# A change to a kernel

A Trainium2 kernel in Tile. Each change is traced through the code before it is run; then its result is given, and at the end why.

## The inputs

From the reference program:

~~~python
D_MODEL = 1024
BATCH = 1
SEQ = 512
DEPTH = 2
CTX_LEN = 256
GRID_W = 64
A_WIDTH = 512
A_GROUPS = 4
CHUNK = 128
B_HEADS = 8
B_QK_DIM = 64
B_V_DIM = 2 * B_QK_DIM
B_WIDTH = B_HEADS * B_V_DIM
QK_COLS = 2 * B_HEADS * B_QK_DIM
Q_BLOCK = 128
ROPE_THETA = 10000.0
C_WIDTH = 512
CONV_W = 3
N_BRANCH = 3
D_FF = 2816
EPS = 1e-6
A_U = 0
A_V = A_U + A_WIDTH
B_Q = A_V + A_WIDTH
B_K = B_Q + QK_COLS
B_V = B_K + QK_COLS
C_IN = B_V + B_WIDTH
GATE = C_IN + 3 * C_WIDTH
IN_COLS = GATE + N_BRANCH * D_MODEL
kernel_name = 'hybrid_sgu_diffattn_shortconv_dit'
_drawn_inputs = setup_inputs
def setup_inputs(seed: int = 0) -> dict:
    key = jax.random.key(seed)
    ks = jax.random.split(key, 32)
    D = D_MODEL
    def nrm(k, shape, scale):
        return jax.random.normal(k, shape, jnp.float32) * scale
    return {
        'x': nrm(ks[0], (BATCH, SEQ, D), 1.0),
        'c': nrm(ks[1], (BATCH, D), 1.0),
        'ctx': nrm(ks[2], (BATCH, CTX_LEN, D), 1.0),
        'c_ctx': nrm(ks[3], (D,), 1.0),
        'ada_w': nrm(ks[4], (DEPTH, D, 6 * D), 0.5 * D ** -0.5),
        'ada_b': nrm(ks[5], (DEPTH, 6 * D), 0.02),
        'norm1_g': 1.0 + nrm(ks[6], (DEPTH, D), 0.02),
        'norm2_g': 1.0 + nrm(ks[7], (DEPTH, D), 0.02),
        'w_in': nrm(ks[8], (DEPTH, D, IN_COLS), D ** -0.5),
        'sgu_ln_g': 1.0 + nrm(ks[9], (DEPTH, A_WIDTH), 0.02),
        'sgu_w': nrm(ks[10], (DEPTH, A_GROUPS, CHUNK, CHUNK), CHUNK ** -0.5),
        'sgu_b': 1.0 + nrm(ks[11], (DEPTH, A_GROUPS, CHUNK), 0.02),
        'q_norm_g': 1.0 + nrm(ks[12], (DEPTH, B_QK_DIM), 0.02),
        'k_norm_g': 1.0 + nrm(ks[13], (DEPTH, B_QK_DIM), 0.02),
        'lam_q1': nrm(ks[14], (DEPTH, B_QK_DIM), 0.1),
        'lam_k1': nrm(ks[15], (DEPTH, B_QK_DIM), 0.1),
        'lam_q2': nrm(ks[16], (DEPTH, B_QK_DIM), 0.1),
        'lam_k2': nrm(ks[17], (DEPTH, B_QK_DIM), 0.1),
        'subln_g': 1.0 + nrm(ks[18], (DEPTH, B_V_DIM), 0.02),
        'conv_w': nrm(ks[19], (DEPTH, CONV_W, C_WIDTH), CONV_W ** -0.5),
        'w_br_a': nrm(ks[20], (DEPTH, A_WIDTH, D), A_WIDTH ** -0.5),
        'w_br_b': nrm(ks[21], (DEPTH, B_WIDTH, D), B_WIDTH ** -0.5),
        'w_br_c': nrm(ks[22], (DEPTH, C_WIDTH, D), C_WIDTH ** -0.5),
        'w_out': nrm(ks[23], (DEPTH, D, D), D ** -0.5),
        'ffn_up': nrm(ks[24], (DEPTH, D, 2 * D_FF), D ** -0.5),
        'ffn_conv_w': nrm(ks[25], (DEPTH, CONV_W, 2 * D_FF), CONV_W ** -0.5),
        'ffn_conv_b': nrm(ks[26], (DEPTH, 2 * D_FF), 0.02),
        'ffn_down': nrm(ks[27], (DEPTH, D_FF, D), D_FF ** -0.5),
    }
def setup_inputs(seed=0):
    import zlib
    import numpy as np
    out = dict(_drawn_inputs(seed))
    spreads = {}
    factors = {'norm1_g': 4.613,
     'norm2_g': 17.838,
     'sgu_ln_g': 50.845,
     'sgu_b': 50.054,
     'q_norm_g': 32.15,
     'k_norm_g': 27.687,
     'lam_q1': 3.558,
     'lam_k1': 11.266,
     'lam_q2': 3.613,
     'lam_k2': 4.852,
     'subln_g': 200.0,
     'ffn_conv_b': 21.031}
    for name, (base, spread) in spreads.items():
        noise = np.random.default_rng([zlib.crc32(name.encode()), seed]).standard_normal(out[name].shape)
        drawn = base * np.exp(spread * noise) if base else spread * noise
        out[name] = __import__('jax').numpy.asarray(drawn.astype(out[name].dtype))
    for name, factor in factors.items():
        out[name] = (out[name] * factor).astype(out[name].dtype)
    return out
~~~

## The kernel

This version passes the check below. Parts that the changes do not touch are left out, as marked.

~~~python
import math
from contextlib import ExitStack
from itertools import islice
import numpy as np
import concourse.bass as bass
import concourse.tile as tile
from concourse import mybir
from concourse.masks import make_identity
F32 = mybir.dt.float32
F32R = mybir.dt.float32r
I32 = mybir.dt.int32
AF = mybir.ActivationFunctionType
ALU = mybir.AluOpType
AX = mybir.AxisListType
PSUM = bass.MemoryType.PSUM
DRAM = bass.MemoryType.DRAM
NL, NC, T, D = 512, 256, 768, 1024
# ... lines 18 to 29 left out
N_VS = 2
def weave(*gens):
    act = [[g, 0.0, float(tot)] for g, tot in gens]
    while act:
        act.sort(key=lambda e: e[1] / e[2])
        e = act[0]
        try:
            e[1] += next(e[0])
        except StopIteration:
            act.remove(e)
# ... lines 40 to 44 left out
        self.keys, self.loaded, self.split = [], 0, 0
# ... lines 46 to 50 left out
            t = self.pool.tile([128, 1024], F32, tag="wraw", bufs=self.rbufs, name="wraw")
# ... lines 52 to 78 left out
        self.nc, self.dram, self.pool, self.bufs, self.limit = nc, dram, pool, bufs, 0
# ... lines 80 to 89 left out
        self.pool, self.bufs = pool, bufs
# ... lines 91 to 97 left out
class Net:
# ... lines 99 to 102 left out
    def rsqrt(self, pool, v, n, tag):
        y = pool.tile([128, n], F32, tag=tag + "y", bufs=1, name="rsy")
        t = pool.tile([128, n], F32, tag=tag + "t", bufs=1, name="rst")
        nv = pool.tile([128, n], F32, tag=tag + "n", bufs=1, name="rsn")
        self.rsqrt_in(y, v, t, nv)
        return y
    def rsqrt_in(self, y, v, t, nv):
        nc = self.nc
        nc.vector.tensor_scalar(y.bitcast(I32), v.bitcast(I32), 1, None, ALU.logical_shift_right)
        nc.vector.tensor_scalar(y.bitcast(I32), y.bitcast(I32), -1, 0x5F3759DF, ALU.mult, ALU.add)
        nc.vector.tensor_scalar(nv, v, -0.5, None, ALU.mult)
        for _ in range(3):
            nc.vector.tensor_tensor(t, y, y, ALU.mult)
            nc.vector.tensor_tensor(t, t, nv, ALU.mult)
            nc.vector.scalar_tensor_tensor(y, t, 1.5, y, ALU.add, ALU.mult)
    def split(self, hi, lo, x):
        self.nc.scalar.copy(hi, x)
        self.nc.vector.tensor_tensor(lo, x, hi.bitcast(F32), ALU.subtract)
    def gemm(self, w, ks, xs, segs, pss, c0=0, first=True, last=True):
# ... lines 122 to 135 left out
        segs = segs or self.segs
        w = w or self.ws.take(*key)
        pss = [self.mm.tile([128, 512], F32, tag="mm", name="mm") for _ in segs]
# ... lines 139 to 151 left out
    def ada_pe(self, l, n):
        nc = self.nc
        ps = self.ad.tile([128, 512], F32, tag="ad", name="ad")
# ... lines 155 to 166 left out
        def fin():
            pt = self.ad.tile([128, 512], F32, tag="ad", name="ad")
# ... lines 169 to 173 left out
    def ada_dve(self, l, n):
# ... lines 175 to 177 left out
        for q in range(8):
# ... lines 179 to 181 left out
            for s in range(ns):
                sc = self.silu[:, q, s:s + 1]
# ... lines 184 to 190 left out
        def fin():
            pt = self.ad.tile([128, 512], F32, tag="ad", name="ad")
            for s in range(ns):
                for i in range(4):
                    nc.tensor.matmul(pt[:, 4 * s + i:4 * s + i + 1], lhsT=acc[s][:, i * 128:(i + 1) * 128],
                                     rhs=self.ones[:, 0:1], start=True, stop=True)
            self.ada_fin([pt[:, 4 * s:4 * s + 4] for s in range(ns)], l, n)
        yield fin
    def ada_chunks(self, f, lst):
        pend = None
        for l, n in lst:
            for i, r in enumerate(f(l, n)):
                if pend and i == 1:
                    pend()
                    pend = None
                if callable(r):
                    pend = r
                else:
                    yield r
        if pend:
            pend()
        yield 500
# ... lines 213 to 217 left out
    def scales_set(self, sc, l, which, c0=0, c1=8):
        g = (PC_N1, PC_N2)[which]
        for s, (a, _) in enumerate(sc):
            self.nc.vector.scalar_tensor_tensor(a[:, c0:c1], self.mod[l][s][:, 24 * which + 8 + c0:24 * which + 8 + c1],
                                                1.0, self.pc[l][:, g + c0:g + c1], ALU.add, ALU.mult)
    def sq_acc(self, pool, k, x, o, m):
# ... lines 224 to 228 left out
        else:
            s = pool.tile([128, T], F32, tag="nsq", bufs=2, name="nsq")
            nc.scalar.activation(s[:, o:o + m], x, AF.Square)
            nc.vector.tensor_tensor(self.acc[:, o:o + m], self.acc[:, o:o + m], s[:, o:o + m], ALU.add)
    def norm_stat(self, o, m):
        nc = self.nc
        nb = m // 128
        ps = self.ad.tile([128, 512], F32, tag="ad", name="st")
        for b in range(nb):
            nc.tensor.matmul(ps[:, b:b + 1], lhsT=self.acc[:, o + b * 128:o + (b + 1) * 128],
                             rhs=self.ones[:, 0:1], start=True, stop=True)
        v = self.small.tile([128, nb], F32, tag=f"nv{nb}", bufs=2, name="nv")
        nc.vector.tensor_scalar(v, ps[:, 0:nb], 1.0 / D, EPS, ALU.mult, ALU.add)
        return self.rsqrt(self.small, v, nb, f"n{nb}")
    def norm_rows(self, dst, r, m):
        nc = self.nc
        ps = self.ad.tile([128, 512], F32, tag="ad", name="st")
        for b in range(m // 128):
            nc.tensor.matmul(ps[:, b * 128:(b + 1) * 128], lhsT=r[:, b:b + 1].to_broadcast([128, 128]),
                             rhs=self.ident, start=True, stop=True)
        nc.scalar.copy(dst, ps[:, :m])
    def norm_h(self):
        self.h = []
        for k in range(8):
            hh = self.slots.tile([128, T], F32R, tag=f"H{2 * k}", name="hh")
            hl = self.slots.tile([128, T], F32R, tag=f"H{2 * k + 1}", name="hl")
            self.h.append((hh, hl))
    def norm_apply(self, tmp, sc, xs, rb, seg, cut=8):
        nc = self.nc
        o, m, s = seg
        a, b = sc[s]
        def scaled(k):
            t = tmp()[:, :m]
            nc.vector.scalar_tensor_tensor(t, xs[k], a[:, k:k + 1], rb, ALU.mult, ALU.mult)
            return t
        t = None
        for k in range(8):
# ... lines 266 to 269 left out
            nc.vector.scalar_tensor_tensor(hl, t, b[:, k:k + 1], hh.bitcast(F32), ALU.add, ALU.subtract)
            t = t1
            yield
    def halves(self, pkeys, segs, evac):
        ws, pss = [], []
        def step(k, part, which=None):
            o = part[0]
            for i, key in enumerate(pkeys):
# ... lines 278 to 283 left out
                if len(pss[i]) == j:
                    pss[i].append(self.mm.tile([128, 512], F32, tag="mm", name="mm"))
# ... lines 286 to 297 left out
    def startup(self, xp, xt, load_x, pkeys, evac):
# ... lines 299 to 304 left out
        ada = self.ada_chunks(self.ada_pe, [(0, 0), (0, 2)])
        for k in range(8):
            next(ada)
            if len(xt) < 8:
                load_x()
            next(ada)
            for o, m, _ in (pa, pb):
# ... lines 312 to 316 left out
        for _ in ada:
            pass
        self.ws.split_to(2)
        sc = self.scales(0, 0)
        self.scales_set(sc, 0, 0, 0, 4)
# ... lines 322 to 328 left out
        ga, gb = (self.norm_apply(tmp, sc, [x[:, o:o + m] for x in xt], rb[:, o:o + m], (o, m, s), 4)
                  for o, m, s in (pa, pb))
        g1 = self.ada_chunks(self.ada_dve, [(0, 1)])
        g3 = self.ada_chunks(self.ada_pe, [(0, 3)])
        next(ga)
        for k in range(4):
            for _ in range(2):
                next(g1)
                next(g3)
            if k < 3:
                next(ga)
# ... lines 340 to 342 left out
        next(g3)
        for k in range(4):
            next(gb)
        for q in (g1, g3):
            for _ in q:
                pass
        self.scales_set(sc, 0, 0, 4, 8)
        next(ga)
        for k in range(4):
            step(k, pb)
        for k in range(4, 8):
            step(k, pa)
            next(ga if k < 7 else gb)
        for k in range(4, 8):
            if k > 4:
                next(gb)
# ... lines 359 to 364 left out
    def boundary(self, pool, l, which, xt, pkeys, segs, evac, tail, xb=None, tmpb=None):
        parts = self.parts()
        (ao, am, _), (bo, bm, _) = parts
        sc = self.scales(l, which)
        self.scales_set(sc, l, which)
# ... lines 370 to 379 left out
        for i, w in enumerate(ws):
            ps = self.mm.tile([128, 512], F32, tag="mm", name="mm")
            self.gemm(w, ks, xs, [parts[0]], [ps])
            resid(m0 + i, parts[0], ps)
        for i, w in enumerate(ws):
            ps = self.mm.tile([128, 512], F32, tag="mm", name="mm")
# ... lines 386 to 395 left out
        ga = self.norm_apply(tmp, sc, xa, rb[:, ao:ao + am], parts[0])
        next(ga)
        for k in range(8):
# ... lines 399 to 402 left out
            if k < 7:
                next(ga)
# ... lines 405 to 411 left out
        gb = self.norm_apply(tmp if both else tmpb, sc, [x[:, bo:bo + bm] for x in xt] if both else xb, rbb, parts[1])
        if both:
            for k in range(8):
                next(gb)
# ... lines 416 to 420 left out
    def attn_load(self, l):
        nc = self.nc
        rl = self.slots.tile([128, T], F32, tag="A7", name="rl")
        nc.gpsimd.dma_start(rl[:, 0:RW_N], self.d["rows"][l:l + 1, :].to_broadcast([128, RW_N]))
        cs = self.slots.tile([128, T], F32, tag="B0", name="cs")[:, 0:512].rearrange("p (i b c) -> p i b c", i=2, b=4)
        nc.gpsimd.dma_start(cs, self.d["rope"])
        return rl, cs
    def attn_setup(self, l, pool, rl, cs):
        nc = self.nc
        row = rl[:, 0:RW_N]
# ... lines 431 to 433 left out
        nc.vector.tensor_scalar(row[:, RW_QG:RW_QG + 64], row[:, RW_QG:RW_QG + 64], -0.125, None, ALU.mult)
        nc.vector.tensor_scalar(row[:, RW_QS:RW_QS + 64], row[:, RW_QS:RW_QS + 64], -0.125, None, ALU.mult)
        nc.vector.tensor_copy(self.gqk, row[:, 0:128].rearrange("p (q c) -> p q c", q=2))
        for i, (tab, r0) in enumerate(((self.cosg, RW_QG), (self.sing, RW_QS))):
            for q in range(2):
                for a in range(2):
                    nc.vector.tensor_tensor(
                        tab[:, q].rearrange("p (b a) c -> p b a c", a=2)[:, :, a, :], cs[:, i],
                        row[:, r0 + 64 * q:r0 + 64 * q + 64].unsqueeze(1).to_broadcast([128, 4, 64]), ALU.mult)
        lt = rl[:, 512:640].rearrange("p (i c) -> p i c", i=2)
        lam = row[:, RW_LAM:RW_LAM + 256].rearrange("p (i s c) -> p i s c", i=2, s=2)
        nc.vector.tensor_tensor(lt, lam[:, :, 0, :], lam[:, :, 1, :], ALU.mult)
        ls = pool.tile([128, 2], F32, tag="ls", name="ls")
        nc.vector.tensor_reduce(ls, lt, AX.X, ALU.add)
# ... lines 448 to 450 left out
        nc.vector.tensor_scalar(self.neglam, ls[:, 1:2], ls[:, 0:1], -lam_init, ALU.subtract, ALU.add)
    def qk_proj(self, l, h, pool, st):
# ... lines 453 to 455 left out
        zs = pool.tile([128, 2, 6, 128], F32, tag="zs", bufs=1, name="zs")
        ss = pool.tile([128, 3, 8], F32, tag="ss", bufs=1, name="ss")
        def stats(c):
            q0 = 0 if l == 0 or c < 2 else 1
            sq = pool.tile([128, 2, 256], F32, tag="rt", bufs=2, name="sq")
            nc.scalar.activation(sq[:, q0:], zs[:, q0:, 2 * c:2 * c + 2, :].rearrange("p q b c -> p q (b c)"), AF.Square)
            nc.vector.tensor_reduce(ss[:, c, 4 * q0:], sq[:, q0:].rearrange("p q (s c) -> p (q s) c", c=64), AX.X, ALU.add)
        for b in range(6 if l == 0 else 4):
            ps = self.mm.tile([128, 512], F32, tag="mm", name="mm")
# ... lines 465 to 476 left out
            nc.scalar.copy(zs[:, :, b, :], ps[:, :256].rearrange("p (q c) -> p q c", q=2))
            if b % 2:
                stats(b // 2)
            yield 1300
        if l == 1:
            ps = self.mm.tile([128, 512], F32, tag="mm", name="mm")
# ... lines 483 to 487 left out
                nc.tensor.matmul(ps[:, :256], lhsT=hi[:, c:c + 128], rhs=hl[:, 512:768], start=False, stop=False)
                nc.tensor.matmul(ps[:, :256], lhsT=lo[:, c:c + 128], rhs=hh[:, 512:768], start=False, stop=(k == 7))
                if k == 3:
                    yield 1300
# ... lines 492 to 504 stand in the diff
        ssf = st["ss"].rearrange("p c s -> p (c s)")
        if l == 1:
            nc.vector.memset(ssf[:, 16:20], 1.0)
        nc.vector.tensor_scalar(ssf, ssf, 1.0 / QD, EPS, ALU.mult, ALU.add)
        st["r"] = self.rsqrt(pool, ssf, 24, "qk")
    def qk_rope(self, l, c, pool, st):
        nc = self.nc
        q0 = 0 if l == 0 or c < 2 else 1
        nq = 2 - q0
        zn = st["zs"][:, q0:, 2 * c:2 * c + 2, :].rearrange("p q b (a e) -> p q (b a) e", a=2)
        rr = st["r"][:, 8 * c + 4 * q0:8 * c + 8].rearrange("p (q s) -> p q s", q=nq)
        nc.vector.tensor_tensor(zn, zn, rr.unsqueeze(3).to_broadcast([128, nq, 4, 64]), ALU.mult)
        yt = pool.tile([128, 2, 4, 64], F32, tag="ry", bufs=2, name="ry")
        y = yt[:, q0:]
        if c < 2:
            t2 = pool.tile([128, 2, 4, 64], F32, tag="rt", bufs=2, name="rt")
            cg, sg = self.cosg[:, :, 4 * c:4 * c + 4, :], self.sing[:, :, 4 * c:4 * c + 4, :]
            nc.vector.tensor_tensor(t2[:, :, :, 0:32], zn[:, :, :, 32:64], sg[:, :, :, 0:32], ALU.mult)
            nc.vector.tensor_tensor(t2[:, :, :, 32:64], zn[:, :, :, 0:32], sg[:, :, :, 32:64], ALU.mult)
            nc.vector.tensor_tensor(y, zn, cg, ALU.mult)
            nc.vector.tensor_tensor(y, y, t2, ALU.add)
        else:
            nc.vector.tensor_tensor(y, zn, self.gqk[:, q0:].unsqueeze(2).to_broadcast([128, nq, 4, 64]), ALU.mult)
        return yt, q0
    def qk_hl(self, yt, q0, pool):
        nc = self.nc
        qs = None
        if q0 == 0:
            qs = pool.tile([128, 4, 192], F32R, tag="qs", bufs=2, name="qs")
            nc.scalar.copy(qs.rearrange("p s (v e) -> p s v e", v=3)[:, :, 0::2, :],
                           yt[:, 0].unsqueeze(2).to_broadcast([128, 4, 2, 64]))
            nc.vector.tensor_tensor(qs[:, :, 64:128], yt[:, 0], qs[:, :, 0:64].bitcast(F32), ALU.subtract)
        ks = pool.tile([128, 4, 128], F32R, tag="ks", bufs=2, name="ks")
        nc.scalar.copy(ks[:, :, 0:64], yt[:, 1])
        nc.vector.tensor_tensor(ks[:, :, 64:128], yt[:, 1], ks[:, :, 0:64].bitcast(F32), ALU.subtract)
        return qs, ks
    def qk_tr(self, l, h, pool, st):
        nc = self.nc
        qT = pool.tile([128, 2, 2, T], F32R, tag="qT", bufs=1, name="qT")
        kT = [self.slots.tile([128, T], F32R, tag=f"B{1 + a}", name="kT") for a in range(2)]
        yield 500
        for c in range(3):
            qs, ks = st.pop(("rope", c))
            t0 = c * 256
            for v in range(3):
                if v < 2 and c == 2 and l == 1:
                    continue
                pt = self.mm.tile([128, 512], F32R, tag="mm", name="mmT")
                for a in range(2):
                    for b in range(2):
                        src = qs[:, 2 * b + a, 64 * v:64 * v + 128] if v < 2 else ks[:, 2 * b + a, :]
                        nc.tensor.transpose(pt[:, (2 * a + b) * 128:(2 * a + b + 1) * 128], src, self.identr)
                pf = pt.bitcast(F32)
                if v < 2:
                    nc.scalar.copy(qT[:, v, :, t0:t0 + 256], pf.rearrange("p (a t) -> p a t", a=2))
                else:
                    for a in range(2):
                        nc.scalar.copy(kT[a][:, t0:t0 + 256], pf[:, 256 * a:256 * a + 256])
                    if c == 0:
                        y2 = self.qk_rope(l, 2, pool, st)
                    if c == 1:
                        st["rope", 2] = self.qk_hl(*y2, pool)
                yield 600
        st["q"], st["k"] = qT, kT
    def v_proj(self, l, h, pool, st):
        nc = self.nc
        w = self.ws.take("v", l, h)
        zv = self.slots.tile([128, T], F32, tag="B0", name="zv")
        for o, m, _ in ((0, 512, 0), (512, 256, 1)):
            ps = self.mm.tile([128, 512], F32, tag="mm", name="mm")
            for q in range(4):
# ... lines 576 to 580 left out
            nc.scalar.copy(zv[:, o:o + m], ps[:, :m])
            yield 2.6 * m
        st["zv"] = zv
    def v_tr(self, l, h, pool, st):
# ... lines 585 to 589 left out
        for b0, nb in ((0, 4), (4, 2)):
            pt = self.mm.tile([128, 512], F32, tag="mm", name="mmT")
            for b in range(nb):
                nc.tensor.transpose(pt[:, b * 128:(b + 1) * 128], zv[:, (b0 + b) * 128:(b0 + b + 1) * 128], self.ident)
            pv = pt[:, :nb * 128].rearrange("p (b e) -> p b e", b=nb)
            nc.scalar.copy(vh[:, b0:b0 + nb, :], pv)
            nc.vector.tensor_tensor(vl[:, b0:b0 + nb, :], pv, vh[:, b0:b0 + nb, :].bitcast(F32), ALU.subtract)
            yield 430
    def c_first(self, key, pss, segs):
        _, l, b, i = key
        nc = self.nc
        if b == 1:
            self.cp[i] = self.slots.tile([128, T], F32, tag=("A4", "A5")[i], name="cp")
        for (o, m, _), ps in zip(segs, pss):
            p = self.cp[i][:, o:o + m]
            if b == 1:
                nc.scalar.copy(p, ps[:, :m])
            else:
                nc.vector.tensor_tensor(p, p, ps[:, :m], ALU.mult)
    def c_fill(self, l, pool, scr):
        nc = self.nc
        segs = self.segs
        n = sum(s[1] for s in segs)
        pc = self.pc[l]
        def half(b, i, evac, kind="c", mid=None):
            w = self.ws.take(kind, l, b, i) if kind == "c" else self.ws.take(kind, l, i)
            for o, m, _ in segs:
                ps = self.mm.tile([128, 512], F32, tag="mm", name="mm")
# ... lines 618 to 626 left out
        def mul(dst):
            def f(o, m, ps):
                nc.vector.tensor_tensor(dst[:, o:o + m], dst[:, o:o + m], ps[:, :m], ALU.mult)
            return f
        ps = self.cp
        def first(i):
            ps[i] = self.slots.tile([128, T], F32, tag="B7", name="cp")
            return half(1, i, lambda o, m, q: nc.scalar.copy(ps[i][:, o:o + m], q[:, :m]))
# ... lines 635 to 645 left out
        for i in range(N_VS):
            v = self.slots.tile([128, T], F32, tag=("B0", "B7")[i], name="vg")
            self.vg.append(v)
            yield half(0, i, lambda o, m, q: nc.scalar.copy(v[:, o:o + m], q[:, :m]), "vs")
    def scores(self, pool, st, t0, k0, nk):
# ... lines 651 to 666 left out
        for a in range(2):
            if nk > 256:
                nc.vector.tensor_reduce(mn[:, a:a + 1], ss[a], AX.X, ALU.min)
            if self.np % 3 < 2:
                pa = self.slots.tile([128, T], F32, tag=f"B{3 + 2 * (self.np % 3) + a}", name="pa")
# ... lines 672 to 678 left out
    def combine(self, p, sm, nk):
# ... lines 680 to 683 left out
        nc.vector.tensor_scalar(p[0][:, :nk], p[0][:, :nk], rc[:, 0:1], None, ALU.mult)
        nc.vector.tensor_tensor(c1, rc[:, 1:2], self.neglam, ALU.mult)
        nc.vector.scalar_tensor_tensor(p[1][:, :nk], p[1][:, :nk], c1, p[0][:, :nk], ALU.mult, ALU.add)
        return p[1]
    def to_at(self, st, a, nk, j, pool):
# ... lines 689 to 692 left out
        for b0 in range(0, nk // 128, 4):
            nb = min(4, nk // 128 - b0)
            pt = self.mm.tile([128, 512], F32, tag="mm", name="mmT")
            for b in range(nb):
                nc.tensor.transpose(pt[:, b * 128:(b + 1) * 128], a[:, (b0 + b) * 128:(b0 + b + 1) * 128], self.ident)
            pv = pt[:, :nb * 128].rearrange("p (b e) -> p b e", b=nb)
            dh = st["ah"][:, b0:b0 + nb, j * 128:j * 128 + 128]
            dl = st["al"][:, b0:b0 + nb, j * 128:j * 128 + 128]
            nc.scalar.copy(dh, pv)
            nc.vector.tensor_tensor(dl, pv, dh.bitcast(F32), ALU.subtract)
    def av(self, st, kt0, nkt, yb, t0):
        nc = self.nc
        po = self.mm.tile([128, 512], F32, tag="mm", name="mmT")
# ... lines 706 to 710 left out
        nc.scalar.copy(yb[:, t0:t0 + 256], po[:, :256])
    def attn(self, l, h, pool, st):
        yb = self.slots.tile([128, T], F32, tag=f"A{h}", name="yb")
        self.yb[h] = yb
        seq = [(0, 0, T), (128, 0, T), (256, 0, T), (384, 0, T)]
        if l == 0:
            seq += [(512, 512, NC), (640, 512, NC)]
        n = len(seq)
        sc, am = {}, {}
        for i in range(n + 4):
            if i >= 4 and (i - 4) % 2:
                tt, kk, nn = seq[i - 4]
                self.av(st, kk // 128, nn // 128, yb, tt - 128)
                yield 1000
            if 0 <= i - 3 < n:
                self.to_at(st, am.pop(i - 3), seq[i - 3][2], (i - 3) % 2, pool)
                yield 700
            if i < n:
                sc[i] = self.scores(pool, st, *seq[i])
            if 0 <= i - 1 < n:
                am[i - 1] = self.combine(*sc.pop(i - 1))
            yield 1300
    def subln(self, l, pool):
        nc = self.nc
        segs = self.segs
        nb = sum(s[1] for s in segs) // 128
        n = nb * 128
        sq = {}
        zsel = pool.tile([128, T], F32R, tag="yk", name="zsel")
        nc.vector.memset(zsel.bitcast(F32)[:, 0:256], 0.0)
        nc.vector.memset(zsel.bitcast(F32)[:, 127:128], 1.0)
        def square(h):
            q = self.slots.tile([128, T], F32, tag=("B6", "B1")[h % 2], name="ssq")
            nc.scalar.activation(q[:, :n], self.yb[h][:, :n], AF.Square)
            hi = pool.tile([128, T], F32R, tag="yk", name="sqh")
            lo = pool.tile([128, T], F32R, tag="yk", name="sql")
            self.split(hi[:, :n], lo[:, :n], q[:, :n])
# ... lines 748 to 751 left out
        pss = [self.ad.tile([128, 512], F32, tag="ad", name="ssum") for _ in segs]
        for h in range(8):
            if h < 5:
                square(h + 3)
            for i, w in enumerate(sq.pop(h)):
                for (o, m, _), ps in zip(segs, pss):
# ... lines 758 to 760 left out
        v = pool.tile([128, T], F32, tag="yk", name="srs")
        for (o, m, _), ps in zip(segs, pss):
            nc.vector.tensor_scalar(v[0:8, o:o + m], ps[0:8, :m], 1.0 / VD, EPS, ALU.mult, ALU.add)
        yield 1500
        pt = self.ad.tile([128, 512], F32, tag="ad", name="ssum")
# ... lines 766 to 793 stand in the diff
            s = src[:, o:o + m] if srcs is None else srcs[i][:, :m]
            if bias is None:
                nc.scalar.activation(dst[:, o:o + m], s, AF.Identity, scale=w[1])
            else:
                nc.scalar.activation(dst[:, o:o + m], s, AF.Identity, scale=w[1], bias=bias)
            nc.vector.scalar_tensor_tensor(dst[:, o + 1:o + m], s[:, :m - 1], w[0], dst[:, o + 1:o + m],
                                           ALU.mult, ALU.add)
            nc.vector.scalar_tensor_tensor(dst[:, o:o + m - 1], s[:, 1:], w[2], dst[:, o:o + m - 1],
                                           ALU.mult, ALU.add)
    def load_c(self, l, pool, scr):
        n = sum(s[1] for s in self.segs)
        self.yc = []
        cl = []
        for i in range(4):
            c = self.slots.tile([128, T], F32, tag=f"B{i}", name="cl")
            self.nc.gpsimd.dma_start(c[:, :n], scr[i][:, :n])
            cl.append(c)
        yield 1000
        for i in range(4):
            c = cl[i]
            yh = pool.tile([128, T], F32R, tag="yk", name="yh")
            yl = pool.tile([128, T], F32R, tag="yk", name="yl")
            self.split(yh[:, :n], yl[:, :n], c[:, :n])
            self.yc.append((yh, yl))
            yield 1000
    def branch_a(self, l, pool):
        nc = self.nc
        segs = self.segs
        n = sum(s[1] for s in segs)
        nb = n // 128
        pc = self.pc[l]
        wst = pool.tile([128, 4, 128], F32, tag="wst", name="wst")
        nc.gpsimd.dma_start(wst, self.d["wst"][l])
        bb = pool.tile([128, 4, 128], F32, tag="bb", name="bb")
        nc.gpsimd.dma_start(bb, self.d["sgub"][l:l + 1].to_broadcast([128, 4, 128]))
# ... lines 829 to 831 left out
        for i in range(N_VS, 4):
            pv = self.fm(("vs", l, i))
            v = self.slots.tile([128, T], F32, tag=f"B{i}", name="vg")
            for (o, m, _), ps in zip(segs, pv):
# ... lines 836 to 842 left out
        def ugate(g):
            pu = self.fm(("u", l, g))
            u = self.slots.tile([128, T], F32, tag=("B4", "B5")[g % 2], name="ug")
            for (o, m, _), ps in zip(segs, pu):
# ... lines 847 to 850 left out
        for b in range(nb):
            pt = self.mm.tile([128, 512], F32, tag="mm", name="mm")
            for i in range(4):
                nc.tensor.transpose(pt[:, i * 128:(i + 1) * 128], vg[i][:, b * 128:(b + 1) * 128], self.ident)
            nc.scalar.copy(vt[:, b, :], pt)
# ... lines 856 to 858 left out
        ve = pool.tile([128, nb], F32, tag="ve", name="ve")
        nc.vector.tensor_scalar(ve, mv[:, 0:nb, 1], EPS, None, ALU.add)
        r = self.rsqrt(pool, ve, nb, "ln")
        for b in range(nb):
            nc.vector.tensor_scalar(vt[:, b, :], vt[:, b, :], mv[:, b, 0:1], r[:, b:b + 1], ALU.subtract, ALU.mult)
# ... lines 864 to 870 stand in the diff
                for b in range(m // 128):
                    nc.tensor.matmul(ps[:, b * 128:(b + 1) * 128], lhsT=vt[:, o // 128 + b, g * 128:(g + 1) * 128],
                                     rhs=wst[:, g, :], start=True, stop=True)
                nc.vector.scalar_tensor_tensor(
# ... lines 875 to 881 stand in the diff
            self.ya.append((yh, yl))
            if g == 0:
                lc = self.load_c(l, pool, self.cscr)
                next(lc)
            if g + 2 < 4:
                ugate(g + 2)
                yield 7800
        for _ in lc:
            pass
        yield 1300
    def gate(self, l, b, j, pool):
        nc = self.nc
        pg = self.fm(("g", l, b, j))
        s = pool.tile([128, T], F32, tag="t1", bufs=2, name="sg")
        for (o, m, _), ps in zip(self.segs, pg):
            nc.scalar.activation(s[:, o:o + m], ps[:, :m], AF.Sigmoid)
        return s
    def merge_ac(self, l, pool):
        nc = self.nc
        segs = self.segs
        n = sum(s[1] for s in segs)
        self.mp = []
# ... lines 904 to 917 stand in the diff
            self.mp.append(mp)
            yield 7800
    def merge_b(self, l, pool):
        nc = self.nc
        segs = self.segs
        n = sum(s[1] for s in segs)
        ybs = []
        for h in range(8):
            yh = pool.tile([128, T], F32R, tag="yk", name="ybh")
            yl = pool.tile([128, T], F32R, tag="yk", name="ybl")
            self.split(yh[:, :n], yl[:, :n], self.yb[h][:, :n])
            ybs.append((yh, yl))
        self.m = []
        for j in range(8):
            sb = self.gate(l, 1, j, pool)
            yield 7800
            pb = self.fm(("wb", l, j), xs=ybs)
            for (o, m, _), ps in zip(segs, pb):
                nc.vector.tensor_tensor(sb[:, o:o + m], sb[:, o:o + m], ps[:, :m], ALU.mult)
            nc.gpsimd.tensor_tensor(sb[:, :n], sb[:, :n], self.mp[j][:, :n], ALU.add)
            mh = self.slots.tile([128, T], F32R, tag=f"A{j}", name="mh")
            ml = self.slots.tile([128, T], F32R, tag=f"B{j}", name="ml")
            self.split(mh[:, :n], ml[:, :n], sb[:, :n])
            self.m.append((mh, ml))
            yield 7800
    def residual(self, dst, x, ps, g, j, seg):
        _, m, s = seg
        self.nc.vector.scalar_tensor_tensor(dst, ps[:, :m], self.mod[self.l][s][:, g + j:g + j + 1], x,
                                            ALU.mult, ALU.add)
# ... lines 947 to 963 left out
    def ffn(self, l, pool, resid):
        nc = self.nc
        segs = self.segs
        n = sum(s[1] for s in segs)
        pc = self.pc[l]
        for gi, (j0, j1) in enumerate(GROUPS):
            act = []
            for j in range(j0, j1):
# ... lines 972 to 981 left out
                def glu(cs=cs, i=j - j0):
                    nc.gpsimd.tensor_tensor(cs[1][:, :n], cs[1][:, :n], cs[0][:, :n], ALU.mult)
                    ah = self.slots.tile([128, T], F32R, tag=f"A{i}", name="ah")
                    al = self.slots.tile([128, T], F32R, tag=f"B{i}", name="al")
                    self.split(ah[:, :n], al[:, :n], cs[1][:, :n])
# ... lines 987 to 999 left out
    def run(self):
        tc, nc, d = self.tc, self.nc, self.d
        S_FULL, S_LAT = ((0, 512, 0), (512, 256, 1)), ((0, 512, 0),)
        def psum_all():
            es = ExitStack()
            self.ad = es.enter_context(tc.tile_pool(name="ad", bufs=2, space=PSUM))
            self.mm = es.enter_context(tc.tile_pool(name="mm", bufs=6, space=PSUM))
            return es
        def run(g):
            for _ in g:
                pass
        with tc.tile_pool(name="const", bufs=1) as const, tc.tile_pool(name="w", bufs=1) as wp, \
                tc.tile_pool(name="slots", bufs=1) as slots, tc.tile_pool(name="scr", bufs=1, space=DRAM) as scr:
            self.slots, self.small = slots, const
            cc = const.tile([128, 8, 2], F32, name="cc")
            nc.scalar.dma_start(cc, d["cc"])
            self.silu = const.tile([128, 8, 2], F32, name="silu")
            nc.scalar.activation(self.silu, cc, AF.Silu)
            self.ws = Stream(nc, d["w"], wp, 2, 3)
            self.ast = Raw(nc, d["ada"], None, 0)
            self.ident = const.tile([128, 128], F32, name="ident")
# ... lines 1021 to 1026 stand in the diff
            for l in range(2):
                t = const.tile([128, PC_N], F32, name=f"pc{l}")
                nc.scalar.dma_start(t, d["pcol"][l])
                self.pc.append(t)
                self.mod.append([const.tile([128, 48], F32, name=f"mod{l}{s}") for s in range(2)])
# ... lines 1032 to 1046 left out
            ada_m = {0: [(0, n) for n in range(4, 12)], 1: [(1, n) for n in range(4, 12)]}
            ada_f = {0: [(1, n) for n in range(4)], 1: []}
            for l in range(2):
# ... lines 1050 to 1060 left out
                with tc.tile_pool(name="attn", bufs=1) as ap, tc.tile_pool(name="pmm", bufs=4, space=PSUM) as self.mm, \
                        tc.tile_pool(name="ps", bufs=2, space=PSUM) as self.sp:
                    self.ws.lo_eng = nc.gpsimd
                    st = [dict() for _ in range(8)]
                    def fill(count):
                        while count:
                            g = next(cgen, None)
                            if g is None:
                                return
                            yield from g
                            count -= 1
                    chalf = 7800 if l == 0 else 5200
                    def project(h):
# ... lines 1074 to 1079 stand in the diff
                        y = self.qk_rope(l, 0, ap, st[h])
                        yield next(vp)
                        st[h]["rope", 0] = self.qk_hl(*y, ap)
                        y = self.qk_rope(l, 1, ap, st[h])
                        yield from vp
                        st[h]["rope", 1] = self.qk_hl(*y, ap)
                    def turn(h, count):
                        weave((self.qk_tr(l, h, ap, st[h]), 6800), (fill(count), count * chalf))
                        run(self.v_tr(l, h, ap, st[h]))
                    p0 = project(0)
                    if gb:
                        for _ in range(8):
                            next(gb)
                            next(p0)
                    self.attn_setup(l, ap, *tabs)
                    run(p0)
                    turn(0, 1)
                    for h in range(8):
                        if h < 7:
                            weave((self.attn(l, h, ap, st[h]), 20200 if l == 0 else 15200), (project(h + 1), 23500))
                            turn(h + 1, 1)
                        else:
                            weave((self.attn(l, h, ap, st[h]), 20200 if l == 0 else 15200), (fill(99), (1 + N_VS) * chalf))
                self.ws.lo_eng = nc.vector
                mmp = psum_all()
                lam_init = 0.8 - 0.6 * math.exp(-0.3 * l)
                self.subg = const.tile([128, 1], F32, tag="subg", bufs=1, name="subg")
                nc.vector.tensor_scalar(self.subg, self.pc[l][:, PC_SUB:PC_SUB + 1], 1.0 - lam_init, None, ALU.mult)
                with tc.tile_pool(name="yk", bufs=16) as yk:
                    class PP:
                        def __init__(self, tmp):
                            self.tmp = tmp
                        def tile(self, shape, dt, tag=None, bufs=None, name=None):
                            if tag == "yk":
                                return yk.tile(shape, dt, tag=tag, name=name)
                            return self.tmp.tile(shape, dt, tag=tag, bufs=bufs or 1, name=name)
                    with tc.tile_pool(name="tmpa", bufs=1) as tmp:
                        pp = PP(tmp)
                        weave((self.branch_a(l, pp), 62000 - 7800 * N_VS), (self.subln(l, pp), 20000))
                    with tc.tile_pool(name="tmpb", bufs=1) as tmp:
                        pp = PP(tmp)
                        def merge():
# ... lines 1122 to 1128 stand in the diff
                n = sum(s[1] for s in self.segs)
                for k in range(8):
                    t = xp.tile([128, T], F32, tag=f"x{k}", name="x")
                    nc.gpsimd.dma_start(t[:, :n], d["xT"][k] if l == 0 else xscr[k])
                    xt.append(t)
                tail = self.w_out(l, xp, xt)
                with tc.tile_pool(name="ff", bufs=1) as fp:
# ... lines 1136 to 1139 left out
                    def resid(mt, s, ps, last, l=l):
                        o, m, _ = s
                        x = y = xt[mt][:, o:o + m]
                        if last and l == 0 and o:
                            if not xb:
                                for tag in ("A6", "B6", "B7"):
                                    t = slots.tile([128, T], F32, tag=tag, name="xb")
# ... lines 1147 to 1156 left out
                    weave((self.ffn(l, fp, resid), 530000),
                          (self.ada_chunks(self.ada_dve, ada_f[l]), 10000 * len(ada_f[l]) + 1000))
# ... lines 1159 to 1169 left out
SHAPES = {
    "w": (N_HALF, 128, 1024), "ada": (N_ADA, 128, 1024), "cc": (128, 8, 2), "xT": (8, 128, T),
    "pcol": (2, 128, PC_N), "rows": (2, RW_N), "rope": (128, 2, 4, 64), "wst": (2, 128, 4, 128), "sgub": (2, 4, 128),
# ... lines 1173 to 1226 left out
def layout(x, net):
# ... lines 1228 to 1249 left out
    ar["rope"] = rope_tables()
# ... lines 1251 to 1262 left out
~~~

## The check

Each version is built for the chip and then run in the instruction-level simulator with its race detector on. The run must end, and the outputs must be finite and agree with the reference within bounds. A version can fail by a data race, a semaphore race, a deadlock, NaN or inf, wrong values, a read of memory that it has not written, or a refusal by the build. The simulator fills memory that was never written with NaN and refuses most reads of bytes that still belong to an earlier tile. Tile gives a tile its slot at its first write; tiles of one tag take their slots in the order in which the code first writes them, while other ready work may be reordered; a deadlock over slots is found when the kernel is built. The race detector takes semaphore waits and drains, with what follows from them, as order. Queue order serves between TensorE's matmuls and transposes, except in the row-tile case below; on another engine it does not order a compute instruction's write after an earlier compute instruction's read, whatever the distance. It also counts as data races, when nothing orders them, two engines on one PSUM bank and 32-partition quadrant, reads included; two matmuls from different row tiles of one tiling mode into one bank and quadrant; and two Pool instructions in which different Q7 cores both read or both write the same 16 partitions, the cores being counted from each operand's start partition. A wait on an engine's compute instruction covers its earlier compute instructions. Most reads of SBUF or PSUM bytes last written under another tensor's name are refused, padding included.

## Change 1, to the kernel above

~~~diff
--- before.py
+++ after.py
@@ -492,13 +492,14 @@
             self.ws.ahead()
             kc = pool.tile([128, 2, 4, 64], F32, tag="ry", bufs=2, name="kc").rearrange("p q s c -> p (q s c)")[:, :256]
             nc.scalar.copy(kc, ps[:, :256])
+            def kc_tr():
+                pt = self.mm.tile([128, 512], F32, tag="mm", name="mmT")
+                for b in range(2):
+                    nc.tensor.transpose(pt[:, b * 128:(b + 1) * 128], kc[:, b * 128:(b + 1) * 128], self.ident)
+                nc.scalar.copy(zs[:, 1, 4:6, :], pt[:, :256].rearrange("p (b c) -> p b c", b=2))
+                stats(2)
+            st["kc"] = kc_tr
             yield 1300
-            pt = self.mm.tile([128, 512], F32, tag="mm", name="mmT")
-            for b in range(2):
-                nc.tensor.transpose(pt[:, b * 128:(b + 1) * 128], kc[:, b * 128:(b + 1) * 128], self.ident)
-            nc.scalar.copy(zs[:, 1, 4:6, :], pt[:, :256].rearrange("p (b c) -> p b c", b=2))
-            stats(2)
-            yield 300
         st["zs"], st["ss"] = zs, ss
     def qk_norm(self, l, h, pool, st):
         nc = self.nc
@@ -766,28 +767,32 @@
         for b in range(nb):
             nc.tensor.transpose(pt[:, b * 8:b * 8 + 8], v[0:8, b * 128:(b + 1) * 128], self.ident[0:8, 0:8])
         v2 = pool.tile([128, T], F32, tag="yk", name="srs")
-        vv, y, t, nv = (v2[:, 64 * i:64 * i + 8 * nb] for i in range(4))
+        vv, w, t, nv = (v2[:, 64 * i:64 * i + 8 * nb] for i in range(4))
+        y = v2[:, 256:256 + 40 * nb].rearrange("p (b c) -> p b c", c=40)
+        nc.vector.memset(y, 0.0)
         nc.vector.tensor_copy(vv, pt[:, 0:8 * nb])
-        self.rsqrt_in(y, vv, t, nv)
+        self.rsqrt_in(w, vv, t, nv)
+        for c in (0, 32):
+            nc.vector.tensor_copy(y[:, :, c:c + 8], w.rearrange("p (b c) -> p b c", c=8))
         yield 3500
-        rh = pool.tile([128, T], F32R, tag="yk", name="rh")
-        rl = pool.tile([128, T], F32R, tag="yk", name="rl")
+        rr = self.slots.tile([128, T], F32R, tag="B7", name="rr")
         for o, m, _ in segs:
             pt = self.ad.tile([128, 512], F32, tag="ad", name="ssum")
             for b in range(m // 128):
-                c = o // 16 + 8 * b
-                nc.tensor.transpose(pt[0:8, b * 128:(b + 1) * 128], y[:, c:c + 8], self.ident)
-            self.split(rh[0:8, o:o + m], rl[0:8, o:o + m], pt[0:8, :m])
-        yield 2500
+                nc.tensor.transpose(pt[0:40, b * 128:(b + 1) * 128], y[:, o // 128 + b, :], self.ident)
+            nc.scalar.copy(rr[0:40, o:o + m], pt[0:40, :m])
+            nc.vector.tensor_tensor(rr[32:40, o:o + m], pt[32:40, :m], rr[32:40, o:o + m].bitcast(F32), ALU.subtract)
+        self.rr = rr
+    def subln_apply(self):
+        nc = self.nc
         for h in range(8):
-            sel = self.identr[0:8, h:h + 1].to_broadcast([8, 128])
-            for o, m, _ in segs:
+            sel = self.sel2[0:40, h:h + 1].to_broadcast([40, 128])
+            for o, m, _ in self.segs:
                 ps = self.mm.tile([128, 512], F32, tag="mm", name="mm")
-                nc.tensor.matmul(ps[:, :m], lhsT=sel, rhs=rh[0:8, o:o + m], start=True, stop=False)
-                nc.tensor.matmul(ps[:, :m], lhsT=sel, rhs=rl[0:8, o:o + m], start=False, stop=True)
+                nc.tensor.matmul(ps[:, :m], lhsT=sel, rhs=self.rr[0:40, o:o + m], start=True, stop=True)
                 nc.vector.scalar_tensor_tensor(self.yb[h][:, o:o + m], self.yb[h][:, o:o + m], self.subg,
                                                ps[:, :m], ALU.mult, ALU.mult)
-            yield 700
+            yield 15000
     def conv(self, dst, src, w, bias, segs, srcs=None):
         nc = self.nc
         for i, (o, m, _) in enumerate(segs):
@@ -864,7 +869,7 @@
         ugate(1)
         yield 7800
         for g in range(4):
-            mx = self.slots.tile([128, T], F32, tag=("B6", "B7")[g % 2], name="mx")
+            mx = self.slots.tile([128, T], F32, tag=("B6", "B1")[g % 2], name="mx")
             lng = pc[:, PC_LNG + g:PC_LNG + g + 1]
             for o, m, _ in segs:
                 ps = self.mm.tile([128, 512], F32, tag="mm", name="mm")
@@ -875,7 +880,7 @@
                     mx[:, o:o + m].rearrange("p (b c) -> p b c", c=128), ps[:, :m].rearrange("p (b c) -> p b c", c=128),
                     lng, bb[:, g, :].unsqueeze(1).to_broadcast([128, m // 128, 128]), ALU.mult, ALU.add)
             u = us.pop(g)
-            nc.gpsimd.tensor_tensor(mx[:, :n], mx[:, :n], u[:, :n], ALU.mult)
+            (nc.gpsimd if g < 2 else nc.vector).tensor_tensor(mx[:, :n], mx[:, :n], u[:, :n], ALU.mult)
             yh = pool.tile([128, T], F32R, tag="yk", name="yh")
             yl = pool.tile([128, T], F32R, tag="yk", name="yl")
             self.split(yh[:, :n], yl[:, :n], mx[:, :n])
@@ -904,14 +909,14 @@
         for j in range(8):
             sa = self.gate(l, 0, j, pool)
             yield 7800
+            sc = self.gate(l, 2, j, pool)
+            yield 7800
             w = self.ws.take("wac", l, j)
             pa = self.fm(None, ks=[0, 1, 2, 3], xs=self.ya, w=w, c0=0)
             mp = self.slots.tile([128, T], F32, tag=f"B{j}", name="mp")
             for (o, m, _), ps in zip(segs, pa):
                 nc.vector.tensor_tensor(mp[:, o:o + m], sa[:, o:o + m], ps[:, :m], ALU.mult)
             pcx = self.fm(None, ks=[0, 1, 2, 3], xs=self.yc, w=w, c0=4)
-            yield 7800
-            sc = self.gate(l, 2, j, pool)
             for (o, m, _), ps in zip(segs, pcx):
                 nc.vector.tensor_tensor(sc[:, o:o + m], sc[:, o:o + m], ps[:, :m], ALU.mult)
             nc.gpsimd.tensor_tensor(mp[:, :n], mp[:, :n], sc[:, :n], ALU.add)
@@ -1021,6 +1026,8 @@
             make_identity(nc, self.ident)
             self.identr = const.tile([128, 128], F32R, name="identr")
             nc.scalar.copy(self.identr, self.ident)
+            self.sel2 = const.tile([40, 8], F32R, name="sel2")
+            nc.vector.tensor_tensor(self.sel2, self.ident[0:40, 0:8], self.ident[0:40, 32:40], ALU.add)
             self.ones = const.tile([128, 128], F32, name="ones")
             nc.vector.memset(self.ones, 1.0)
             self.pc, self.mod = [], []
@@ -1074,6 +1081,9 @@
                         yield from self.qk_proj(l, h, ap, st[h])
                         vp = self.v_proj(l, h, ap, st[h])
                         yield next(vp)
+                        if l:
+                            st[h]["kc"]()
+                            yield next(vp)
                         self.qk_norm(l, h, ap, st[h])
                         yield next(vp)
                         yield next(vp)
@@ -1122,7 +1132,7 @@
                             yield from self.merge_ac(l, pp)
                             yield from self.merge_b(l, pp)
                         self.ast.start(tmp, len(ada_m[l]), 2, nc.gpsimd)
-                        weave((merge(), 312000), (self.ada_chunks(self.ada_dve, ada_m[l]), 9000 * len(ada_m[l]) + 1000))
+                        weave((merge(), 312000), (self.subln_apply(), 312000), (self.ada_chunks(self.ada_dve, ada_m[l]), 9000 * len(ada_m[l]) + 1000))
                 xpool = tc.tile_pool(name=f"x{l + 1}", bufs=1)
                 xp = xpool.__enter__()
                 xt = []
~~~

### Trace

1. Hunks in diff order.
 - `qk_proj`: the context-key transposes move into closure `kc_tr`, stored at `st["kc"]`; tags ry, mm, zs, ss, rt.
 - `subln`: a `[128, nb, 40]` block `y` in `v2`, one transpose per block to 40 PSUM rows, result in `rr` (slots tag B7); the two yk tiles `rh`, `rl` go.
 - `subln_apply`: new generator; one K=40 matmul per head and segment, scaling `self.yb[h]` in place.
 - `branch_a`: `mx` tags change from B6/B7 to B6/B1; the multiply moves to VectorE for g of 2 and 3.
 - `merge_ac`: gate 2 is projected before the "wac" weights are taken.
 - `run`: constant `sel2` `[40, 8]`; `project` calls `st[h]["kc"]()` when l is 1; the merge weave gains `subln_apply`.

2. `kc_tr`: do its reads come before another tile takes the buffer? `kc` has tag "ry" with bufs=2. `project` runs `qk_proj`, then one `next(vp)`, then `st[h]["kc"]()`, then `qk_norm`, and only then `qk_rope(l, 0, ...)`, the next "ry" tile of that head. `turn(h)` has finished with its own `qk_rope(l, 2, ...)` before `project(h + 1)` starts. `stats(2)` still fills `ss[:, 2, 4:]` before `qk_norm` reads it, and `nc.vector.memset(ssf[:, 16:20], 1.0)` covers the rest. One extra `next(vp)` needs `v_proj` to yield at least five times; lines 576 to 580 are left out, so nothing is concluded from that.

3. The `subln` layout, with nb = 6. `vv, w, t, nv` start at columns 0, 64, 128 and 192, each 48 wide, ending at 240. `y` covers 256 to 496 of 768. `memset(y, 0.0)` then two copies at c = 0 and 32 put the eight heads in columns 0 to 7 and 32 to 39, leaving zeros at 8 to 31. Each transpose has 128 input partitions and writes `pt[0:40, ...]`. ScalarE writes all of `rr[0:40, o:o + m]`, so no row of the later K=40 read is unwritten. VectorE then replaces rows 32 to 39 with value minus rounded value. It has one PSUM input and one SBUF input, both starting at partition 32, which respects the one-PSUM-input rule of the Trainium skill's "PSUM — Partial Sum Buffer" page.

4. `sel2`: `ident[0:40, 0:8]` has ones at rows 0 to 7, and `ident[0:40, 32:40]` at rows 32 to 39. Both inputs start at partition 0. The sum selects row h and row 32 + h, so the product is high plus low for head h, broadcast to 128 output partitions. The arithmetic agrees with the removed pair of matmuls.

5. Does `subln_apply` finish before `merge_b` reads `self.yb`? `merge_ac` now yields 3 × 7800 × 8 = 187200 and `merge_b` 2 × 7800 × 8 = 124800, total 312000. `subln_apply` yields 15000 per head, so head 7 is traced when merge stands near 105000. `merge_b` starts at 187200, and `mp` with tag B7 (j = 7) is first written near 179400. Both follow the last read of `rr`. This order holds.

6. The `merge_ac` order. Gate 2 and gate 0 both use tag "t1" with bufs=2: `sa` and `sc` of one j take the two buffers, and the next `sa` waits for the earlier one, whose last reader is the `mp` multiply. No cycle there. The order of weight takes becomes gate 0, gate 2, wac; how the stream treats an order is in left-out lines, so nothing is claimed.

7. Tag B7 for `rr`. The earlier owner is `vg[1]`, written in `c_fill` under `("B0", "B7")[i]`. Its last readers are in `branch_a`: the transposes into `vt`, ahead of the `mx` loop. None of those readers needs `rr`, so `rr` may wait for them without a cycle. With `mx` moved off B7, no later tile in `branch_a` competes for it.

8. Tag B1 for `mx`. Who else uses B1 in `branch_a`? `load_c` allocates `tag=f"B{i}"` for i = 0 to 3, so `cl[1]` is a B1 tile. Run the g loop.
 - g = 0: `mx` is B6; its `yh`, `yl` are yk tiles. Then `lc = self.load_c(...)` and `next(lc)`, which runs to the first `yield 1000`, after the four `dma_start` calls. So `cl[1]` is first written into B1 here.
 - g = 1: `mx` is B1. Its first write is the `scalar_tensor_tensor` out of `ps`. It needs B1 free, that is, every reader of `cl[1]` done.
 - The reader of `cl[1]` is `self.split(yh[:, :n], yl[:, :n], c[:, :n])` in the second loop of `load_c`. It is traced only from `for _ in lc: pass`, after g = 3.

9. Can that reader run earlier than its place in the code? Its input is ready once the DMA lands. But it writes new yk tiles, and tiles of one tag are first written in code order. The yk tiles of g = 1 (`yh`, `yl` of `mx`) come ahead of those of `cl[0]` and `cl[1]`. So the chain is:
 - `mx` of g = 1 waits for B1, held by `cl[1]`;
 - `cl[1]` waits for its split, which first-writes a yk tile;
 - that yk tile must follow the yk tile of g = 1;
 - the yk tile of g = 1 is `split` of `mx` of g = 1.
 The chain returns to its start. Sixteen yk buffers do not help, because the block is the order and not the count.

10. Could B1 go to `mx` of g = 1 ahead of `cl[1]`? The `next(lc)` stands under `if g == 0`, after `self.ya.append`, so its writes precede g = 1 in code. Same-tag order puts `cl[1]` first. Could `subln` come between? It uses B1 for `ssq` of odd h, but wherever those fall, `cl[1]` still precedes `mx` of g = 1. Before the change, g = 1 took B7, which `load_c` never uses, so the loads on B0 to B3 could stay held until after the loop. B6 for g = 0 and 2 is likewise clear of `load_c`.

11. The VectorE multiply for g of 2 and 3 has two SBUF inputs, `mx` and `u`, both starting at partition 0, so the different-quadrant hang of the Trainium skill's "VectorE: DVE Perf Modes" page does not arise. It plays no part in the cycle.

12. Weighing. The arithmetic of the stacked high/low rows, the delayed `yb` scaling and the `kc` delay hold on the printed lines. The cycle among `mx` (g = 1), `cl[1]` and the yk order is present in layer 0 already and on every schedule. A deadlock over slots is found when the kernel is built, ahead of any simulation. The left-out stream order and `v_proj` yields remain unseen and weigh little. Forecast: the build should report a deadlock over tag B1.

Verdict before the run: it deadlocks (chance of passing: 5 in 100).

### Result

The version deadlocked.

~~~text
DeadlockException: Deadlock detected!
Tile wraw_6781 (needed by I-6782, InstDMACopy from kernel.py::52) is waiting for a slot of tag 'wraw' (without tag= or offset=, a tile's tag is its name) of pool 'w' (bufs=2); all of that tag's slots are held by wraw_6586, wraw_6693.
Tile mx_6711 (needed by I-6717, InstTensorScalarPtr from kernel.py::879) is waiting for a slot of tag 'B1' of pool 'slots' (bufs=1); all of that tag's slots are held by cl_6633.
Tile mm_6803 (needed by I-6804, InstMatmult from kernel.py::877) is waiting for a slot of tag 'mm' (without tag= or offset=, a tile's tag is its name) of pool 'mm' (bufs=6); all of that tag's slots are held by mm_6712, mm_6718, mm_6727, mm_6728, mm_6787, mm_6793.
If the tiles on a line above must be live at the same time, raise bufs= for their tag or give some of them another tag.
  line 1269, in kernel: net = build(nc, SHAPES)
  line 1175, in build: with tile.TileContext(nc) as tc:
~~~

## Trying a fix

Steps 8 to 10 found this fault: `mx_6711`, needed by I-6717 at line 879, waits for B1 (bufs=1), held by `cl_6633`. The `wraw` and `mm` lines show work stuck behind it. `mx` needs a tag clear of `load_c` and `rr`; B6 supplies it without moving the loads.

~~~diff
--- before.py
+++ after.py
@@ -870,5 +870,5 @@
         yield 7800
         for g in range(4):
-            mx = self.slots.tile([128, T], F32, tag=("B6", "B1")[g % 2], name="mx")
+            mx = self.slots.tile([128, T], F32, tag="B6", name="mx")
             lng = pc[:, PC_LNG + g:PC_LNG + g + 1]
             for o, m, _ in segs:
~~~

Each `mx` now waits only for the previous one, whose multiply and split stand earlier in the code, so the yk order no longer closes a cycle. B1 is left to `ssq` and then `cl[1]`, and B7 to `rr`. No space is added. The remaining risks are faults that the stopped run never reached, in the new weight order and the 40-row matmul. The printed order and arithmetic favour a pass. Chance of passing: 82 in 100.

The patched version passed the check.

The pass confirms that the build completes once `mx` leaves B1, and that the rest of the change passes with it; the patched version was not run on a chip. The patch cures the fault for the check. It gives up the alternation of `mx` over two slots. Starting `load_c` after g = 3 should also keep the order free of the cycle; it was not tried. "waits only for the previous one" is false for g = 0: even-h `ssq` tiles also use B6.

## Why change 1 failed

The rule comes from the check: tiles of one tag are first written in code order. A single slot whose holder is freed only by an instruction that first writes a tile of a second tag cannot serve a tile whose own outputs come earlier in that second tag. In the passing kernel B7 protected g = 1, since `load_c` uses only B0 to B3.

On a chip. The build stops while the instructions are being ordered, so no program exists and nothing reaches a chip.

The trace in hindsight. The forecast was right, and by the real cause; steps 8 and 9 decided it.

Recounted, these numbers hold: 240 and 496 columns; 187200 + 124800 = 312000; head 7 at 105000; `mp` for j = 7 at 179400; five `next(vp)` calls in layer 1.

Steps 2 and 6 left the `v_proj` yields and the stream order open on left-out lines. The patched version keeps those lines, and the `rr`, `sel2` and `kc` changes, as the change wrote them. Its pass shows that `v_proj` yields often enough and that the new order of weight takes is accepted. The message names no layer; by the printed code the cycle stands in layer 0 already, because `branch_a` and `load_c` take the same tags in both layers.

To carry over. When a change moves a tile to another tag of a single-slot pool, list every tile of that tag in code order, split generators included. Then check that no reader or writer of the holder waits, directly or through other work (the first-write order of another tag, for one), on the waiting tile or its outputs.
